# A change to a kernel

A Trainium2 kernel in Tile. Each change is traced through the code before it is run; then its result is given, and at the end why.

## The inputs

From the reference program:

~~~python
D_MODEL = 1024
BATCH = 1
SEQ = 1024
DEPTH = 2
DEC_BATCH = 8
DEC_SEQ = 16
PAST_LEN = 128
CHUNK = 64
N_LAYERS_A = DEPTH // 2
N_LAYERS_B = DEPTH - N_LAYERS_A
HEAD_DIM = 64
N_HEADS = D_MODEL // HEAD_DIM
N_KV_HEADS = 4
GROUP = N_HEADS // N_KV_HEADS
WINDOW_A = 128
LEFT_CHUNKS_A = WINDOW_A // CHUNK
LEFT_CHUNKS_B = 8
WINDOW_B = LEFT_CHUNKS_B * CHUNK
MAX_REL = 128
N_REL = 2 * MAX_REL + 1
D_FF = 4 * D_MODEL
EPS = 1e-6
NEG = -1e30
kernel_name = "yoco_chunk_stream_encoder_step"
_drawn_inputs = setup_inputs
def setup_inputs(seed: int = 0) -> dict:
    key = jax.random.key(seed)
    ks = jax.random.split(key, 24)
    nrm = lambda k, shape, scale: jax.random.normal(k, shape, jnp.float32) * scale
    len_a = min(WINDOW_A, PAST_LEN)
    len_b = min(WINDOW_B, PAST_LEN)
    qkv_w = (N_HEADS + 2 * N_KV_HEADS) * HEAD_DIM
    return {
        "x_prompt": nrm(ks[0], (BATCH, SEQ, D_MODEL), 1.0),
        "x_sample": nrm(ks[1], (DEC_BATCH, DEC_SEQ, D_MODEL), 1.0),
        "cache_k_a": nrm(ks[2], (N_LAYERS_A, DEC_BATCH, len_a, N_KV_HEADS, HEAD_DIM), 1.0),
        "cache_v_a": nrm(ks[3], (N_LAYERS_A, DEC_BATCH, len_a, N_KV_HEADS, HEAD_DIM), 1.0),
        "cache_k_b": nrm(ks[4], (DEC_BATCH, len_b, N_KV_HEADS, HEAD_DIM), 1.0),
        "cache_v_b": nrm(ks[5], (DEC_BATCH, len_b, N_KV_HEADS, HEAD_DIM), 1.0),
        "g_attn": 1.0 + nrm(ks[6], (DEPTH, D_MODEL), 0.05),
        "g_mlp": 1.0 + nrm(ks[7], (DEPTH, D_MODEL), 0.05),
        "w_qkv_a": nrm(ks[8], (N_LAYERS_A, D_MODEL, qkv_w), D_MODEL ** -0.5),
        "g_q_a": 1.0 + nrm(ks[9], (N_LAYERS_A, HEAD_DIM), 0.05),
        "g_k_a": 1.0 + nrm(ks[10], (N_LAYERS_A, HEAD_DIM), 0.05),
        "sink_a": nrm(ks[11], (N_LAYERS_A, N_HEADS), 0.5),
        "w_o_a": nrm(ks[12], (N_LAYERS_A, N_HEADS * HEAD_DIM, D_MODEL), (N_HEADS * HEAD_DIM) ** -0.5),
        "g_kv": 1.0 + nrm(ks[13], (D_MODEL,), 0.05),
        "w_kv": nrm(ks[14], (D_MODEL, 2 * N_KV_HEADS * HEAD_DIM), D_MODEL ** -0.5),
        "g_k_b": 1.0 + nrm(ks[15], (HEAD_DIM,), 0.05),
        "w_q_b": nrm(ks[16], (N_LAYERS_B, D_MODEL, N_HEADS * HEAD_DIM), D_MODEL ** -0.5),
        "g_q_b": 1.0 + nrm(ks[17], (N_LAYERS_B, HEAD_DIM), 0.05),
        "rel_bias_b": nrm(ks[18], (N_LAYERS_B, N_HEADS, N_REL), 0.5),
        "w_o_b": nrm(ks[19], (N_LAYERS_B, N_HEADS * HEAD_DIM, D_MODEL), (N_HEADS * HEAD_DIM) ** -0.5),
        "w_up": nrm(ks[20], (DEPTH, D_MODEL, D_FF), D_MODEL ** -0.5),
        "w_down": nrm(ks[21], (DEPTH, D_FF, D_MODEL), D_FF ** -0.5),
    }
def setup_inputs(seed=0):
    import zlib
    import numpy as np
    out = dict(_drawn_inputs(seed))
    spreads = {}
    factors = {'g_q_a': 4.268, 'g_q_b': 8.0, 'sink_a': 7.199}
    for name, (base, spread) in spreads.items():
        noise = np.random.default_rng([zlib.crc32(name.encode()), seed]).standard_normal(out[name].shape)
        drawn = base * np.exp(spread * noise) if base else spread * noise
        out[name] = __import__('jax').numpy.asarray(drawn.astype(out[name].dtype))
    for name, factor in factors.items():
        out[name] = (out[name] * factor).astype(out[name].dtype)
    return out
~~~

## The kernel

This version passes the check below. Parts that the changes do not touch are left out, as marked.

~~~python
from contextlib import ExitStack, nullcontext
import numpy as np
import concourse.bass as bass
import concourse.tile as tile
from concourse import mybir
F32 = mybir.dt.float32
F32R = mybir.dt.float32r
AF = mybir.ActivationFunctionType
ALU = mybir.AluOpType
AX = mybir.AxisListType
PE = mybir.EngineType.PE
P = 128
D = 1024
KC = D // P
NT = 8
# ... lines 16 to 22 left out
FB = 256
# ... lines 24 to 52 left out
C_SL = 544
C_SL2 = 560
C_ISL = 576
C_SLS = 592
C_W = 596
def shape_constants():
    c = np.zeros((P, C_W), np.float32)
    q = np.arange(P)[:, None]
    k = np.arange(2 * P)[None, :]
    ba = np.abs(q + P - k).astype(np.float32)
    ba[:64, 192:256] = BIG
    ba[64:, 0:64] = BIG
    c[:, C_BA : C_BA + 256] = ba
    sa = np.full((P, 288), BIG, np.float32)
    i = np.arange(16)
    for hh in range(4):
        for b in range(2):
            r = slice(hh * 32 + b * 16, hh * 32 + b * 16 + 16)
            sa[r, b * P : (b + 1) * P] = P + i[:, None] - np.arange(P)[None, :]
            sa[r, 256 + b * 16 : 256 + b * 16 + 16] = np.abs(i[:, None] - i[None, :])
    c[:, C_SA : C_SA + 288] = sa
    s = np.array(SLOPES, np.float32)
    c[:, C_SL : C_SL + H] = s
    c[:, C_SL2 : C_SL2 + H] = s * s / HD
    c[:, C_ISL : C_ISL + H] = 1.0 / s
    c[:, C_SLS : C_SLS + KV] = s.reshape(KV, G).T[np.arange(P) // 32]
    return c
def halves(t):
    return [t[:, 0:4], t[:, 4:8]]
class Build:
    def __init__(self, tc, ins, outs):
        self.tc = tc
        self.nc = tc.nc
        self.ins = ins
        self.outs = outs
# ... lines 88 to 93 stand in the diff
            pools[tag] = st.enter_context(
                self.tc.tile_pool(
                    name=f"ps_{name}_{tag}", bufs=bufs, space=bass.MemoryType.PSUM,
                    reuse_waits="tile",
                )
            )
        self.roles = {r: (pools[t], t) for r, t in roles.items()}
    def pool(self, st, name, bufs=1, side=None):
        return st.enter_context(
            self.tc.tile_pool(name=name, bufs=bufs, side=side, reuse_waits="tile")
        )
    def pad(self, st, name, n, side=None):
        self.pool(st, name, side=side).tile([P, n], F32, tag="pad", name="pad")
    def split(self, hi, lo, src, hi_eng="act", lo_eng="dve"):
        nc = self.nc
        if hi_eng == "act":
            a = nc.scalar.copy(hi, src)
        elif hi_eng == "pool":
            a = nc.gpsimd.tensor_copy(hi, src)
        else:
            a = nc.vector.tensor_copy(hi, src)
        e = nc.vector if lo_eng == "dve" else nc.gpsimd
        return a, e.tensor_tensor(lo, src, hi.bitcast(F32), ALU.subtract)
    def raw(self, shape):
        self.nraw += 1
        pool, tag = self.raws[self.nraw % len(self.raws)]
        return pool.tile(shape, F32, tag=tag, name=tag, bufs=2)
    def load_block(self, dst, w, n0, g, ks=range(0, KC, 2), act=False):
        nc = self.nc
        wr = w.rearrange("(k p) n -> p k n", p=P)
        for k0 in ks:
            raw = self.raw([P, 2, 512])
            nc.sync.dma_start(raw, wr[:, k0 : k0 + 2, n0 : n0 + 512])
            split = lambda k0=k0, raw=raw: self.split_g(
                dst[:, 0, k0 : k0 + 2, :], dst[:, 1, k0 : k0 + 2, :], raw, g, k0, act
# ... lines 129 to 133 left out
    def load_wo(self, dst, w, half, ks):
        for k in ks:
            raw = self.raw([P, D])
            r0 = (half * 4 + k) * P
            self.nc.sync.dma_start(raw, w[r0 : r0 + P, :])
            def split(k=k, raw=raw, paced=self.later is not None):
                a, _ = self.split(dst[:, 0, k, :], dst[:, 1, k, :], raw)
# ... lines 141 to 154 left out
    def split_g(self, hi, lo, raw, g, k0, act):
        nc = self.nc
        for k in range(raw.shape[1]):
            s = self.gcol[:, g * KC + k0 + k : g * KC + k0 + k + 1]
            if "g" in self.engs and not act:
                nc.gpsimd.tensor_scalar(hi[:, k], raw[:, k], s, 1.0, ALU.mult, ALU.mult)
            else:
                z = nc.scalar.activation(hi[:, k], raw[:, k], AF.Copy, scale=s)
                if act:
                    self.behind(self.lp, z)
            nc.vector.scalar_tensor_tensor(
                lo[:, k], raw[:, k], s, hi[:, k].bitcast(F32), ALU.mult, ALU.subtract
            )
    def wslot(self, kc=KC, n=512):
        self.nw += 1
        return self.wa[(self.nw + 1) % 2].tile([P, 2, kc, n], F32R, tag="w", name="w")
    def stats(self, small, junk, x, t):
        nc = self.nc
        ssq = small.tile([P, 1], F32, tag="xssq", name="xssq")
        nc.scalar.activation(junk, x, AF.Square, accum_out=ssq)
        nc.vector.tensor_scalar(self.vx[:, t : t + 1], ssq, 1.0 / D, EPS, ALU.mult, ALU.add)
# ... lines 176 to 190 left out
    def q_stage1(self, work, small, ps, t, nb, fold):
# ... lines 192 to 194 left out
        qr = work.tile([P, 8, HD], F32, tag="qr", name="qr", bufs=self.qrb)
# ... lines 196 to 210 left out
    def q_stage2(self, qpool, qr, t):
        pt = self.transpose_pairs(qr, 4)
        qT = qpool.tile([P, 2, G, P], F32R, tag="qT", name="qT", bufs=2)
# ... lines 214 to 233 left out
    def kv_stage1(self, work, small, ps, t, gk, gq8, gkq8, vst, v8, kout, vout):
        nc = self.nc
        ps3 = ps[:, 0:256].rearrange("p (h d) -> p h d", d=HD)
        kw = work.tile([P, 2, KV, HD], F32, tag="kw", name="kw")
# ... lines 238 to 262 left out
        return self.k_stack(work, kn, gq8 if kout is not None else gkq8)
    def k_stack(self, work, kn, gq8):
        nc = self.nc
        ks = work.tile([P, KV, HD], F32, tag="ks", name="ks")
# ... lines 267 to 294 left out
    def load_halves(self, layer, half, t, a, b, e=None):
# ... lines 296 to 302 left out
    def pv_store(self, apool, pv, dst, j):
        nc = self.nc
        t = apool.tile([P, 512], F32, tag="pvt", name="pvt", bufs=2)
# ... lines 306 to 311 left out
    def pv_out(self, apool, pv, oT, j):
        nc = self.nc
        t = apool.tile([64, 2, 2, P], F32, tag="pvt", name="pvt", bufs=1)
# ... lines 315 to 323 left out
    def score_a(self, apool, small, t, j, qT, probs):
        nc = self.nc
        t0 = max(0, t - 1)
        W = (t - t0 + 1) * P
# ... lines 328 to 331 left out
        p = apool.tile([P, G, 256], F32, tag="p", name="p", bufs=self.pb)
        for i2 in range(0, G, 2):
            s = self.psum("s", [P, 2, 256], "ps_s")
            for i in range(i2, i2 + 2):
                for v in range(2):
                    mv = self.KT[:, t0 : t + 1, j, v, :]
# ... lines 338 to 374 left out
    def score_b(self, apool, small, t, j, qT, probs):
        nc = self.nc
        t0 = max(0, t - 4)
        nk = t - t0 + 1
# ... lines 379 to 389 left out
        for i2 in range(0, G, 2):
# ... lines 391 to 396 left out
            for i in range(len(sf)):
                mm(sf[i], i2 + i, t0, nf)
            sn2 = self.psum("s", [P, 2, 256], "ps_sn")
            sn = [sn2[:, 0, 0:near], sn2[:, 1, 0:near]]
            for i in range(2):
                mm(sn[i], i2 + i, t0 + nf, nk - nf)
# ... lines 403 to 415 left out
            for i in range(2):
                h = i2 + i
                p = apool.tile([P, 640], F32, tag="p", name="p", bufs=self.pb)
# ... lines 419 to 438 left out
    def score_w(self, apool, small, t, j, qT, probs):
        nc = self.nc
        t0 = max(0, t - 4)
        nk = t - t0 + 1
# ... lines 443 to 447 left out
        for i2 in range(0, G, 2):
            sl = [self.psum("s", [P, 512], "ps_s")[:, 0:W] for _ in range(2)]
            for i in range(2):
                for v in range(2):
                    nc.tensor.matmul(
                        sl[i], qT[:, i2 + i, :], self.KT[:, t0 : t0 + nk, j, v, :],
# ... lines 454 to 466 left out
            for i in range(2):
                h = i2 + i
                p = apool.tile([P, 640], F32, tag="p", name="p", bufs=self.pb)
# ... lines 470 to 498 left out
        kb = up.tile([P, 288], F32R, tag="kb", name="kb")
# ... lines 500 to 554 left out
        pt2 = self.psum("u", [P, 3, P], "ps_utp")
        nc.tensor.transpose(pt2[:, 0, :], p[:, 0:128], self.ident)
        nc.tensor.transpose(pt2[:, 1, :], p[:, 128:256], self.ident)
        nc.tensor.transpose(pt2[:, 2, :], pn, self.ident)
        pts = up.tile([P, 3, P], F32, tag="pts", name="pts")
        nc.scalar.copy(pts, pt2)
        yield
        po = self.psum("u", [64, 2, 2, 32], "ps_uo")
        pof = po.rearrange("p a b q -> p (a b q)")
        nc.tensor.matmul(pof, vc[:, 0, :], pts[:, 0, :], start=True, stop=False)
        nc.tensor.matmul(pof, vc[:, 1, :], pts[:, 1, :], start=False, stop=False)
        nc.tensor.matmul(pof, v8[:, j * HD : j * HD + HD], pts[:, 2, :], start=False, stop=True)
        so = up.tile([P, 2, 32], F32, tag="so", name="so")
        for par in range(2):
            nc.scalar.copy(so[par * 64 : par * 64 + 64], po[:, :, par, :])
        nc.sync.dma_start(
            self.oTd[layer][j // 2][ST][:, 0, 2 * (j % 2) : 2 * (j % 2) + 2, bp * 32 : bp * 32 + 32], so
        )
    def load_gvec(self, pool, g, tag, mul=None):
        t = pool.tile([P, HD], F32, tag=tag, name=tag)
        self.nc.sync.dma_start(t, g.partition_broadcast(P))
        if mul is not None:
            self.nc.vector.tensor_scalar(t, t, mul, None, ALU.mult)
        return t
    def x_in(self, t):
        return self.xp_in[t * P : (t + 1) * P, :] if t < NT else self.xs_in
    def norm(self, small, junk, x):
        nc = self.nc
        ssq = small.tile([P, 1], F32, tag="mssq", name="mssq")
        nc.scalar.activation(junk, x, AF.Square, accum_out=ssq)
        ms = small.tile([P, 1], F32, tag="mms", name="mms")
        nc.vector.tensor_scalar(ms, ssq, 1.0 / D, EPS, ALU.mult, ALU.add)
        rs = small.tile([P, 1], F32, tag="mrs", name="mrs")
        nc.gpsimd.tensor_tensor(rs, ms, self.mhalf[:, 0:1], ALU.pow)
        return nc.vector.scalar_tensor_tensor(x, x, rs, self.gb, ALU.mult, ALU.mult)
# ... lines 590 to 596 stand in the diff
            lo, hi = slice(0, 512), slice(512, 1024)
            def O(t, z):
                if t in self.kept:
                    xs[t] = self.kept[t]
                    return
# ... lines 602 to 608 stand in the diff
                with self.tc.high_priority(WO_PRIO) if len(osp) < 2 else nullcontext():
                    load_o(t, z)
            def load_o(t, z):
                o = work.tile([P, 4, P], F32, tag=f"o{z}", name="o")
                oh = work.tile([P, 4, P], F32R, tag=f"oh{z}", name="oh")
                ol = work.tile([P, 4, P], F32R, tag=f"ol{z}", name="ol")
                self.last = oh.bitcast(F32)
                self.load_halves(layer, 1, t, o, lambda: self.last, nc.vector)
                self.split(oh, ol, o)
                osp[t] = oh, ol
            def M(t):
                x = xs[t]
                for n in range(2) if t not in self.wo_done else ():
                    nn = slice(n * 512, n * 512 + 512)
                    ps = self.psum("m", [P, 512], "ps_wo")
                    self.wo_proj(ps, *osp[t], wo, nn)
                    nc.vector.tensor_tensor(x[:, nn], ps, x[:, nn], ALU.add)
# ... lines 626 to 632 stand in the diff
                    nc.tensor.transpose(ps[:, k, :], src[:, k * P : (k + 1) * P], self.ident)
                self.split(dst[0][:, d, c], dst[1][:, d, c], ps)
            def S(i):
                x1, x2 = xs[i], xs[i + NT // 2]
                s = self.sums() if i else self.sums0
                tt = nc.gpsimd.tensor_tensor
                tt(s[0], x2[:, lo], x2[:, hi], ALU.add)
                tt(s[1], s[0], x1[:, lo], ALU.subtract)
                tt(s[2], x1[:, lo], x2[:, lo], ALU.subtract)
                tt(s[3], x1[:, hi], s[1], ALU.subtract)
                return [x1[:, lo], x1[:, hi], x2[:, hi], *s]
            def T(i, src):
                c = slice(i * P, i * P + P)
                for p in (0, 1, 2, 3, 4, 5, 6):
                    turn(src[p], sx[p], c, slice(0, 4))
# ... lines 648 to 659 stand in the diff
                for f in pend:
                    f()
                pend = []
                if t == ST:
                    def sample():
                        for h in range(2):
                            turn(xs[ST][:, h * 512 : h * 512 + 512], x8, slice(0, P), slice(4 * h, 4 * h + 4))
                    pend.append(sample)
                elif (t + 4) % NT in ready:
                    i = t % 4
                    T(i, S(i))
            for f in pend:
                f()
    def combos(self, a11, a12, a21, a22, s):
        tt = self.nc.vector.tensor_tensor
        tt(s[0], a21, a22, ALU.add)
        tt(s[1], s[0], a11, ALU.subtract)
        tt(s[3], a12, s[1], ALU.subtract)
        tt(s[2], a11, a21, ALU.subtract)
    def mm3(self, ps, ah, al, bh, bl, first, last):
        mm = self.nc.tensor.matmul
        a = mm(ps, ah, bh, start=first, stop=False, skip_group_check=True)
        mm(ps, ah, bl, start=False, stop=False, skip_group_check=True)
        return a, mm(ps, al, bh, start=False, stop=last, skip_group_check=True)
    def behind(self, a, b):
        self.tc.add_manual_dep(b.ins, a.ins.name, AFTER, reason="order")
    def follow(self, a, b):
        if self.pe is not None:
            self.behind(self.pe, a)
        self.pe = b
    def up_pools(self, st, layer):
        sx = [None] * 8
        for p in (6, 2, 3, 5, 7, 4, 1, 0):
            pool = self.pool(st, f"h{p}_{layer}", side="right")
            shape = [P, KC, P] if p == 7 else [P, 4, NT // 2 * P]
            sx[p] = [pool.tile(shape, F32R, tag=f"sx{v}", name="sx") for v in range(2)]
        qp = self.pool(st, f"uq{layer}", side="right")
        rp = self.pool(st, f"ur{layer}", side="right")
        return sx[:7], sx[7], (qp, rp)
    def up_raw(self, layer, pools, b):
        rp = pools[1]
        wu = self.ins["w_up"][layer].rearrange("(h k p) n -> h p k n", h=2, p=P)
        raw = []
        for h in range(2):
            r = rp.tile([P, 4, FB], F32, tag="r", name="ru", bufs=3)
            self.nc.sync.dma_start(r, wu[h, :, :, b * FB : (b + 1) * FB])
            raw.append(r)
        return raw
    def mlp_up(self, layer, sx, x8, rp, raw0):
        nc = self.nc
        tt = nc.vector.tensor_tensor
        with ExitStack() as st:
            self.psum_pools(
# ... lines 713 to 720 stand in the diff
            hp = self.pool(st, f"uh{layer}")
            def weights(b):
                raw = self.up_raw(layer, rp, b) if b else raw0
                quad = []
                for h in range(2):
                    q = [
                        take(f"q{b % 2}{v}") if h else rp[0].tile([P, 4, FB], F32R, tag=f"q{v}", name="wq")
                        for v in range(2)
                    ]
                    self.split(q[0], q[1], raw[h])
                    quad.append(q)
                b11, b12 = raw[0][:, :, 0:P], raw[0][:, :, P:FB]
                b21, b22 = raw[1][:, :, 0:P], raw[1][:, :, P:FB]
                t = b11, b22, b12, b21
                tt(t[0], b12, b11, ALU.subtract)
                tt(t[2], b22, b12, ALU.subtract)
                tt(t[1], b22, t[0], ALU.subtract)
                tt(t[3], b21, t[1], ALU.subtract)
                ts = [None] * 4
                for n in (1, 2, 0, 3):
                    w = take(f"t{b % 2}{n}")
                    self.split(w[:, 0], w[:, 1], t[n])
                    ts[n] = w[:, 0], w[:, 1]
                q = lambda h, n: [quad[h][v][:, :, n * P : n * P + P] for v in range(2)]
                return quad, [q(0, 0), q(1, 0), q(1, 1), ts[3], ts[0], ts[1], ts[2]]
            def act(t, src):
                a = nc.scalar.activation(t, src, AF.Relu)
                nc.scalar.activation(t, t, AF.Square)
                return a
            def sample(eh, quad):
                s8 = self.psum("s", [P, FB], "ps_s8")
                z = []
                for h in range(2):
                    for k in range(4):
                        kk = h * 4 + k
# ... lines 756 to 811 left out
            def wtile(tag):
                return home[tag].tile([P, 4, FB] if tag[0] == "q" else [P, 2, 4, P], F32R, tag=tag, name="w")
            new = {t: wtile(t) for tags in groups for t in tags}
            take = lambda tag: new.pop(tag) if tag in new else wtile(tag)
            self.pe = None
            for b in range(NFB):
                quad, ws = weights(b)
                eh = [hp.tile([P, 3 * 3 * P], F32, tag="h", name="h", bufs=7) for _ in range(2)]
# ... lines 820 to 827 left out
                else:
                    self.forms_odd(b // 2, even + eh, hp.tile([P, 3 * 3 * P], F32, tag="h", name="ht", bufs=7))
# ... lines 830 to 883 left out
    def mlp_down(self, layer, out):
# ... lines 885 to 887 left out
        with ExitStack() as st:
            self.psum_pools(st, f"dn{layer}", dict(z=(2, 1), c=(6, 1)), dict(c="c"))
            kinds = dict(
                a=([P, 2, 4, 3 * P], F32R), w=([P, 2, 4, 512], F32R), r=([P, 4, 512], F32),
                s=([P, 4, 512], F32), x=([P, D], F32),
                o=([P, 3, 512], F32),
            )
            homes, slots, xs = {}, {}, {}
# ... lines 896 to 970 left out
            def split_w(n):
                if n < total:
                    w = ws[n] = take(f"w{n % 2}")
                    low[n].append(self.split(w[:, 0], w[:, 1], src.pop(n))[1])
            def split_h(n):
                if n < total:
                    a = aa[n]
                    low[n] = [self.split(a[:, 0], a[:, 1], a[:, 1].bitcast(F32))[1]]
            low, total_of = {}, {}
            banks = None
# ... lines 981 to 983 left out
            def start_x(n):
                for o in X_AT[layer].get(n, ()):
                    opened[o] = n
                    for t in PARTS[o // 2]:
                        if t not in xs:
                            xs[t] = take(f"x{t}")
                        if o == HELD:
                            load(xs[t][:, N[o % 2]], self.xd[t][:, N[o % 2]])
            def store_x(o, t):
                if o == HELD and o in opened:
                    nc.sync.dma_start(out(t)[:, N[1]], xs[t][:, N[1]])
                elif o // 2 and last[o // 2] == n:
                    nc.gpsimd.dma_start(self.xd[t], xs[t], accum_op=ALU.add)
# ... lines 997 to 1017 left out
            self.behind(self.marks[-1], low[0][1])
            for z in (*low[0], total_of.get(1)):
# ... lines 1020 to 1022 left out
            for n, (s, p, g, first, final, reads, _) in enumerate(seq):
# ... lines 1024 to 1032 left out
                for z in low.get(n + 1, ()):
                    chain(z)
                if first:
                    banks = [self.psum("c", [P, 512], "ps_c") for _ in range(3)]
                a, w = aa.pop(n), ws.pop(n)
                adds, whole = {}, {}
                for o, v in reads:
                    if o not in opened:
                        if n > max(last[1:]) + 1:
                            adds[o] = [xs[t][:, N[o % 2]] for t in PARTS[2]]
# ... lines 1043 to 1047 left out
                for i in range(3):
# ... lines 1049 to 1051 left out
                    z = [
                        self.mm3(
                            banks[i], a[:, 0, k, c], a[:, 1, k, c], w[:, 0, k], w[:, 1, k],
# ... lines 1055 to 1059 left out
                    for o, v in reads:
                        if o in adds:
                            nc.scalar.activation(adds[o][i], banks[i], AF.Copy, scale=float(v))
# ... lines 1063 to 1067 left out
                        x = xs[t][:, N[o % 2]]
                        if opened[o] is not None and o != HELD:
                            nc.scalar.activation(x, banks[i], AF.Copy, scale=float(v))
# ... lines 1071 to 1073 left out
                        chain(tt(x, x, banks[i], ALU.add if v > 0 else ALU.subtract))
# ... lines 1075 to 1127 left out
    def prep_gains(self):
        nc, I = self.nc, self.ins
        with ExitStack() as st:
            self.psum_pools(st, "pg", dict(m=(1, 1)), dict(m="m"))
# ... lines 1132 to 1149 left out
    def run(self):
# ... lines 1151 to 1157 left out
        self.order = list(range(NT)) + [ST]
        self.out_order = [0, 1, ST] + list(range(2, NT))
        with ExitStack() as top:
            cp = self.pool(top, "const")
            self.pad(top, "edge", 104, "right")
            dp = top.enter_context(tc.tile_pool(name="dram", bufs=1, space=bass.MemoryType.DRAM))
# ... lines 1164 to 1168 left out
            self.identr = cp.tile([P, P], F32R, tag="identr", name="identr")
            nc.vector.tensor_copy(self.identr, eye)
            self.ident = self.identr.bitcast(F32)
            self.mhalf = const([P, 8], "mhalf")
            nc.vector.memset(self.mhalf, -0.5)
            self.gcol = const([P, 5 * KC], "gcol")
            self.vx = const([P, NTILE], "vx")
            self.ex = const([P, NTILE], "ex")
            self.rx = const([P, NTILE], "rx")
            self.ivx = const([P, NTILE], "ivx")
            def dram(shape, name):
                return dp.tile(shape, F32, tag=name, name=name)
            self.oTd = [
                [
                    [dram([P, 2 if t < NT and CFG[l]["o2"] else 1, 4, P], f"oTd{l}_{b}_{t}")
                     for t in range(NTILE)]
                    for b in range(2)
                ]
                for l in range(2)
            ]
            self.xp = [dram([3, P, D], f"xp{i}") for i in range(3)]
            self.xd = {t: self.xp[i][n] for i in range(3) for n, t in enumerate(PARTS[i])}
            self.hTd = [dram([P, 2, KC, P], f"hTd{t}") for t in range(NTILE)]
            self.hd = [dram([P, RANK, 4, 3 * P], f"hd{n}") for n in range(2)]
            self.qT8d = [[dram([P, 512], f"qT8d{l}_{j}") for j in range(KV)] for l in range(2)]
            self.o2 = [c["o2"] for c in CFG]
            self.kT8d = [dram([P, KV, P], f"kT8d{l}") for l in range(2)]
            self.prep_gains()
            flat = lambda a: a.rearrange("b s h d -> (b s) (h d)")
            self.kv_out = [
                {7: (flat(nka_p[0]), flat(nva_p[0])), ST: (flat(nka_s[0]), flat(nva_s[0]))},
                {t: tuple(flat(a)[(t - 4) * P : (t - 3) * P, :] for a in (nkb_p, nvb_p))
                 for t in range(4, NT)},
            ]
            self.kv_out[1][ST] = flat(nkb_s), flat(nvb_s)
            y = lambda t: y_pf[t * P : (t + 1) * P, :] if t < NT else y_sf
            for layer in range(2):
                with ExitStack() as st:
                    low = st.enter_context(ExitStack())
                    self.rawp = self.pool(low, f"raw{layer}", 2)
                    self.wa = [self.pool(low, f"wa{layer}")]
                    self.nw = 0
                    keep = self.pool(low, f"keep{layer}")
                    self.gb = keep.tile([P, D], F32, tag="gb", name="gb")
                    self.sums = lambda: [
                        keep.tile([P, 512], F32, tag=f"s{n}", name="s") for n in range(4)
                    ]
                    self.sums0 = self.sums()
                    self.kept = {}
                    with ExitStack() as more:
                        self.wa.append(self.pool(more, f"wb{layer}"))
                        wo = self.attention(layer)
                    sx, x8, rp = self.up_pools(st, layer)
                    raw0 = self.up_raw(layer, rp, 0)
                    self.wo_phase(layer, sx, x8, wo)
                    low.close()
                    self.mlp_up(layer, sx, x8, rp, raw0)
                self.mlp_down(layer, y if layer else lambda t: self.xd[t])
    def sinks(self, ring):
        nc, I = self.nc, self.ins
        self.cst = ring.tile([P, C_W], F32, tag="cst", name="cst")
        nc.sync.dma_start(self.cst, I["consts"])
        self.sink = ring.tile([P, H], F32, tag="sink", name="sink")
        nc.sync.dma_start(self.sink, I["sink_a"][0].partition_broadcast(P))
        self.usink = ring.tile([P, H], F32, tag="usink", name="usink")
        nc.vector.tensor_tensor(self.usink, self.sink, self.cst[:, C_ISL : C_ISL + H], ALU.mult)
        nc.vector.tensor_scalar(self.usink, self.usink, -1.0, None, ALU.mult)
        self.ssink = ring.tile([P, KV], F32, tag="ssink", name="ssink")
        sk = I["sink_a"][0]
        for i in range(G):
            nc.sync.dma_start(
                self.ssink[i * 32 : i * 32 + 32, :],
                sk[i : i + 13 : 4].partition_broadcast(32),
            )
        self.nslope = ring.tile([P, KV], F32, tag="nslope", name="nslope")
        nc.vector.tensor_scalar(self.nslope, self.cst[:, C_SLS : C_SLS + KV], -1.0, None, ALU.mult)
        self.susink = ring.tile([P, KV], F32, tag="susink", name="susink")
        rsl = ring.tile([P, KV], F32, tag="rsl", name="rsl")
        nc.vector.reciprocal(rsl, self.nslope)
        nc.vector.tensor_tensor(self.susink, self.ssink, rsl, ALU.mult)
    def attention(self, layer):
        nc, I = self.nc, self.ins
        A = layer == 0
        if A:
# ... lines 1253 to 1264 left out
        psp = () if A else cfg["psp"]
        self.engs = cfg["eng"]
        self.later = None
        with ExitStack() as st:
            roles = dict(s="s", m="m", n=cfg["n"], q=cfg["q"], t="g", v="g", u="g", x="s")
            roles = {r: tag if tag in cfg["banks"] else "g" for r, tag in roles.items()}
            self.psum_pools(st, f"at{layer}", cfg["banks"], roles)
            small = self.pool(st, f"sm{layer}", 4 if A else 3)
            self.pad(st, f"smpad{layer}", 32 if A else 256)
            hpool = self.pool(st, f"ht{layer}")
            work = self.pool(st, f"work{layer}")
            ring = self.pool(st, f"ring{layer}")
            self.pad(st, f"ringpad{layer}", 168 if A else 64)
# ... lines 1278 to 1280 left out
            self.scratch = lambda s, d, n: work.tile(s, d, tag="scr", name=n, bufs=2)
# ... lines 1282 to 1285 left out
            self.raws = [(self.rawp, "raw")]
# ... lines 1287 to 1292 left out
            second = cfg["second"]
            hts, qTs, qss, kss, probs, oTs, xr = {}, {}, {}, {}, {}, {}, {}
            x_src = self.x_in if A else lambda t: self.xd[t]
            def X(t):
                if A:
                    xr[t] = work.tile([P, D], F32, tag="x", name="x", bufs=2)
                elif t == ST:
                    nb = cfg["bias_bufs"]
                    x = ring.tile([P, G, 256], F32, tag="biasB", name="x", bufs=nb)
                    xr[t] = x.rearrange("p g k -> p (g k)")
                else:
                    xr[t] = self.rawp.tile([P, D], F32, tag="raw", name="x")
                nc.sync.dma_start(xr[t], x_src(t))
            def N(t, at="h"):
# ... lines 1307 to 1311 left out
                elif at == "p" and A:
                    hh = apool.tile([P, 2, 4, P], F32R, tag="p", name="hh", bufs=cfg["p_bufs"])
                    hl = apool.tile([P, 2, 4, P], F32R, tag="p", name="hl", bufs=cfg["p_bufs"])
# ... lines 1315 to 1318 left out
                else:
                    n = cfg["p_bufs"]
                    hh = [apool.tile([P, 4, P], F32R, tag="p", name="hh", bufs=n) for _ in range(2)]
                    hl = [apool.tile([P, 4, P], F32R, tag="p", name="hl", bufs=n) for _ in range(2)]
                self.transpose_x(x, hh, hl)
                self.stats(small, self.scratch([P, D], mybir.dt.bfloat16, "junk"), x, t)
                self.token_scales(t, True)
                hts[t] = hh, hl
                if at == "h" and t and not (t == NT - 1 == second[0]):
# ... lines 1328 to 1333 left out
            def R(t):
                if t == NT - 1 == second[0]:
                    return
                if A and t == ST:
                    hh = work.tile([P, 2, 4, P], F32R, tag="x", name="hh", bufs=2)
                    hl = work.tile([P, 2, 4, P], F32R, tag="x", name="hl", bufs=2)
# ... lines 1340 to 1355 left out
            def K1(t, role="m"):
                def done(ps):
                    ko, vo = self.kv_out[layer].get(t, (None, None))
                    vst, v = (self.VS[:, t], None) if t < NT else (None, v8)
                    kss[t] = self.kv_stage1(work, small, ps, t, gk, gq8, gkq8, vst, v, ko, vo)
                return chunks(t, lambda: wkv, done, role)
            def K2(t):
                if t < NT:
                    self.k_transpose(kss.pop(t), [self.KT[:, t, :, v] for v in range(2)])
                else:
                    kt8 = self.rawp.tile([P, KV, P], F32R, tag="raw", name="kt8")
                    self.k_transpose(kss.pop(t), [kt8])
                    nc.sync.dma_start(self.kT8d[layer], kt8.bitcast(F32))
            def Q1(t, nb, role="m"):
                def done(ps):
                    qss[t] = self.q_stage1(work, small, ps, t, nb, A)
# ... lines 1372 to 1378 left out
            def kts(g):
                t, j = groups[g]
                t0 = max(0, t - (1 if A else 4))
                p = probs.pop((t, j))
                if A:
# ... lines 1384 to 1386 left out
                n = t - t0 + 1
                return [(get(kt), self.VS[:, t0 + kt, j, :], kt == 0, kt == n - 1) for kt in range(n)]
            def S():
                for g, (t, j) in enumerate(groups):
                    if not A and g in (15, 16):
                        bias_b(g - 13)
                    f = self.score_a if A else self.score_b
                    if not A and self.sb and t in (2, 3):
# ... lines 1395 to 1398 left out
            def O(g, pv):
                t, j = groups[g]
                if self.o2[layer]:
                    self.pv_store(apool, pv, self.oTd[layer][j // 2][t], j)
                    return
                if j % 2 == 0:
                    oTs[t] = work.tile([P, 4, P], F32, tag="oT", name="oT")
                self.pv_out(apool, pv, oTs[t], j)
                if j % 2 == 1:
                    nc.sync.dma_start(self.oTd[layer][j // 2][t][:, 0], oTs[t])
            def V(g, fills=()):
# ... lines 1410 to 1434 left out
                O(g, pv)
# ... lines 1436 to 1441 left out
            def WO(t, half):
# ... lines 1443 to 1445 left out
                if kind == 0:
                    oh = work.tile([P, 4, P], F32R, tag="ks", name="oh")
                    ol = work.tile([P, 4, P], F32R, tag="kw", name="ol")
                elif kind == 1:
                    oh = work.tile([P, 4, P], F32R, tag="qr", name="oh", bufs=self.qrb)
                    ol = work.tile([P, 4, P], F32R, tag="qr", name="ol", bufs=self.qrb)
# ... lines 1452 to 1454 left out
                self.split(oh, ol, o, "pool" if "O" in self.engs else "act", "pool" if "o" in self.engs else "dve")
                home = cfg["xt"].get(("AB"[half], t))
                if home == "x":
                    xt = work.tile([P, D], F32, tag="x", name="xo", bufs=2)
                elif home in ("hh", "hl"):
                    xt = hpool.tile([P, D], F32, tag=home, name="xo")
                else:
                    xt = self.rawp.tile([P, D], F32, tag="raw", name="xo")
                if home == "keep":
# ... lines 1464 to 1466 left out
                def chunk(i):
# ... lines 1468 to 1472 left out
                    self.wo_proj(ps, oh, ol, wo[half], nn, [k])
# ... lines 1474 to 1478 left out
            def bias_b(j):
                b = ring.tile([P, G, 256], F32, tag="biasB", name="biasB", bufs=cfg["bias_bufs"])
# ... lines 1481 to 1486 left out
            groups = [(t, j) for b in range(2) for t in (second if b else range(NT)) for j in (2 * b, 2 * b + 1)]
            wq = {}
            wkv = self.wslot()
            if A:
# ... lines 1491 to 1520 left out
            if A:
# ... lines 1522 to 1535 left out
            if A:
# ... lines 1537 to 1570 left out
            order = st.enter_context(ExitStack())
            if cfg["order"]:
                order.enter_context(self.tc.manual_schedule(engines=cfg["order"]))
# ... lines 1574 to 1576 left out
            def prefetch(g):
                for c, t in plan.get(g, ()):
                    if c in "AB":
                        pre[c, t] = WO(t, "AB".index(c))
            def work_of(g):
                f = []
                for c, t in plan.get(g, ()):
# ... lines 1584 to 1587 left out
            plan = cfg["plan"]
            wo = [None, None]
# ... lines 1590 to 1598 left out
            def load(n, i):
                if n == 0:
                    if i == 0:
                        wq[1] = self.wslot()
                    if 2 not in psp:
                        self.load_block(wq[1], wq_src, 512, gq, [2 * i], A)
                    else:
                        self.load_split(wq[1], 2, [2 * i, 2 * i + 1])
                else:
                    if i == 0:
                        wo[n - 1] = self.wslot(4, 1024)
                    if n + 2 not in psp:
                        self.load_wo(wo[n - 1], wo_src, n - 1, [i])
                    else:
                        self.load_split(wo[n - 1], n + 2, [i])
            def settle(f):
                late, self.later = self.later, [] if A else None
                for i, z in enumerate(late or ()):
                    f.insert(len(f) * i // len(late) + i, z)
            if A:
                self.later = []
            for s in range(2 * NT):
# ... lines 1621 to 1642 left out
                elif s == 6:
                    R(second[1] if A else ST)
                elif n < 2 * NT:
                    R(second[n - NT])
# ... lines 1647 to 1650 left out
                if q < 2 * NT:
                    f.insert(cfg["q2"], lambda: Q2(second[q - NT] if q >= NT else q, q // NT))
# ... lines 1653 to 1656 left out
                if s == 4 and A:
                    R(ST)
                if s == 6 and not A:
                    R(second[1])
                loads(2 * s + 1)
                u_prev = u
            self.later = None
            run(work_of(32))
            self.wo_done = {t for g in plan for c, t in plan[g] if c == "B"}
            for _ in u_prev:
                pass
            for xt in self.kept.values():
                n = self.norm(small, self.scratch([P, D], mybir.dt.bfloat16, "junk"), xt)
                self.behind(self.mark, n)
            order.close()
        return wo[1]
def make_plan(tail, second):
    plan = {}
    for s in range(2 * NT):
        if s + 2 < NT:
            plan[2 * s] = [("Q", s + 2)]
        elif s + 2 < 2 * NT:
            plan[2 * s] = [("R", second[s + 2 - NT])]
        if s + 3 < NT:
            plan[2 * s + 1] = [("K", s + 3)]
    plan[13] = [("R", ST)]
    plan.update(tail)
    return plan
SECOND = [[7, 0, 4, 1, 5, 2, 6, 3], list(range(NT))]
WO_PRIO = 600
AFTER = mybir.DependencyInfo(mybir.DependencyClass.NoSync, mybir.DependencyReason.DATA)
EARLY = (300, 150, 110, 90)
DOWN_HOME = (
    "s1", "r0", "o0", "+512", "s0", "o1", "+512", "r3", "x5", "x6", "x7", "bias", "r4", "r5", "+384", "x8", "x0", "x2", "+640",
    "a0", "x1", "x3", "x4", "r6", "a1", "a2", "w0", "w1", "r7", "r8", "r9", "r10",
)
TAIL = 6
LATER = 3
AHEAD = 3
X_AT = ({1: (4, 5), 12: (2, 3)}, {1: (4, 5), 12: (2, 3), 33: (1,)})
HELD = 1
WO_ORDER = [[0, 4, 1, 5, 2, 6, 7, 3, ST], [0, 4, 1, 5, 6, 2, 7, 3, ST]]
# ... lines 1699 to 1705 stand in the diff
_INS = [
    "x_prompt", "x_sample", "cache_k_a", "cache_v_a", "cache_k_b", "cache_v_b",
    "g_attn", "g_mlp", "w_qkv_a", "g_q_a", "g_k_a", "sink_a", "w_o_a",
    "g_kv", "w_kv", "g_k_b", "w_q_b", "g_q_b", "rel_bias_b", "w_o_b", "w_up", "w_down",
]
_OUTS = [
    ((1, 1024, 1024), "float32"),
    ((8, 16, 1024), "float32"),
    ((1, 1, 128, 4, 64), "float32"),
    ((1, 1, 128, 4, 64), "float32"),
    ((1, 512, 4, 64), "float32"),
    ((1, 512, 4, 64), "float32"),
    ((1, 8, 16, 4, 64), "float32"),
    ((1, 8, 16, 4, 64), "float32"),
    ((8, 16, 4, 64), "float32"),
    ((8, 16, 4, 64), "float32"),
]
def kernel(**inputs):
    import concourse.bacc as bacc
    from concourse.bass_utils import run_bass_kernel_spmd
    nc = bacc.Bacc("TRN2", target_bir_lowering=False, num_devices=1, dynamic_dma_scratch_size=2048)
    arrays, ins = {}, {}
    given = {n: np.ascontiguousarray(inputs[n]) for n in _INS}
    given["consts"] = shape_constants()
    given["eye"] = np.eye(P, dtype=np.float32)
    for name, a in given.items():
        arrays[f"in_{name}"] = a
        ins[name] = nc.dram_tensor(
            f"in_{name}", a.shape, mybir.dt.from_np(a.dtype), kind="ExternalInput"
        ).ap()
    outs = []
    for i, (shape, dtype) in enumerate(_OUTS):
        dt = mybir.dt.from_np(np.dtype(dtype))
        outs.append(nc.dram_tensor(f"out_{i}", shape, dt, kind="ExternalOutput").ap())
    with tile.TileContext(nc, **TC_KW) as tc:
        Build(tc, ins, outs).run()
    r = run_bass_kernel_spmd(nc, [arrays], core_ids=[0])
    return tuple(r.results[0][f"out_{i}"] for i in range(len(_OUTS)))
~~~

## The check

Each version is built for the chip and then run in the instruction-level simulator with its race detector on. The run must end, and the outputs must be finite and agree with the reference within bounds. A version can fail by a data race, a semaphore race, a deadlock, NaN or inf, wrong values, a read of memory that it has not written, or a refusal by the build. The simulator fills memory that was never written with NaN and refuses most reads of bytes that still belong to an earlier tile. Tile gives a tile its slot at its first write; tiles of one tag take their slots in the order in which the code first writes them, while other ready work may be reordered; a deadlock over slots is found when the kernel is built.

## Change 1, to the kernel above

~~~diff
--- before.py
+++ after.py
@@ -88,6 +88,9 @@
     def psum(self, role, shape, name):
         pool, tag = self.roles[role]
         return pool.tile(shape, F32, tag=tag, name=name)
+    def psum_junk(self):
+        pool, tag = self.roles["j"]
+        return pool.tile([P, D], mybir.dt.bfloat16, tag=tag, name="junk")
     def psum_pools(self, st, name, banks, roles):
         pools = {}
         for tag, (bufs, _) in banks.items():
@@ -590,7 +593,7 @@
     def wo_phase(self, layer, sx, x8, wo):
         nc = self.nc
         with ExitStack() as st:
-            self.psum_pools(st, f"wo{layer}", dict(m=(4, 1), g=(3, 1)), dict(m="m", n="g"))
+            self.psum_pools(st, f"wo{layer}", dict(m=(4, 1), g=(3, 1), j=(1, 1)), dict(m="m", n="g", j="j"))
             work = self.pool(st, f"wow{layer}")
             small = self.pool(st, f"wosm{layer}", 2)
             osp, xs = {}, {}
@@ -602,7 +605,7 @@
                 if len(xs) % 5 < 2:
                     xs[t] = self.rawp.tile([P, D], F32, tag="raw", name="x")
                 else:
-                    xs[t] = work.tile([P, D], F32, tag="x", name="x", bufs=3)
+                    xs[t] = work.tile([P, D], F32, tag="x", name="x", bufs=3 if layer else 2)
                 nc.sync.dma_start(xs[t], self.xd[t])
                 if t in self.wo_done:
                     return
@@ -626,7 +629,7 @@
                 if t not in self.wo_done:
                     nc.scalar.dma_start(self.xd[t], x)
                 if t not in self.kept:
-                    self.norm(small, work.tile([P, D], mybir.dt.bfloat16, tag="junk", name="junk"), x)
+                    self.norm(small, self.psum_junk(), x)
             def turn(src, dst, c, d):
                 ps = self.psum("n", [P, 4, P], "ps_n")
                 for k in range(4):
@@ -648,12 +651,13 @@
             order = WO_ORDER[layer]
             ready, pend = set(), []
             z = 0
+            zs = 1 if layer else 2
             for t in order[:2]:
-                O(t, z % 2)
+                O(t, z % zs)
                 z += t not in self.wo_done
             for n, t in enumerate(order):
                 if n + 2 < NTILE:
-                    O(order[n + 2], z % 2)
+                    O(order[n + 2], z % zs)
                     z += order[n + 2] not in self.wo_done
                 M(t)
                 ready.add(t)
@@ -713,8 +717,8 @@
                 st, f"up{layer}", dict(x=(2, 1), z=(2, 1), y=(2, 1), s=(1, 1), t=(1, 1)),
                 dict(x="x", y="y", z="z", s="s", t="t"),
             )
-            groups = [[f"t0{n}" for n in (1, 2, 0, 3)] + ["q00", "q01"], ["t11", "t12"], ["t10", "t13"], ["q10", "q11"]]
-            home = {}
+            groups = [[f"t0{n}" for n in (1, 2, 0, 3)], ["t11", "t12"], ["t10", "t13"], ["q10", "q11"]]
+            home = dict(q00=rp[0], q01=rp[0])
             for n, tags in enumerate(groups):
                 wp = self.pool(st, f"uw{n}_{layer}")
                 home.update((t, wp) for t in tags)
@@ -1699,7 +1703,7 @@
 CFG = [
     dict(banks=dict(g=(5, 1), s=(2, 1), m=(1, 1)), q_bufs=4, order={}, second=SECOND[0], plan=make_plan({15: [('A', 0)], 17: [('A', 1)], 19: [('A', 2)], 21: [('A', 3)], 23: [('A', 4)], 25: [('A', 5)], 30: [('A', 7)], 31: [('A', 6)], 32: [('A', 8), ('B', 0), ('B', 4), ('B', 7)]}, SECOND[0]),
         la=3, prio=0, xt={('A', 8): 'x', ('B', 7): 'x', ('B', 0): 'keep', ('B', 4): 'keep'}, late=0, eng='cgu', k2=3, q2=9, lead=3, sf=0, up=(99, 2, 0, 3), ld=((9, 9, 10, 10), (11, 11, 12, 13), (26, 27, 28, 29)), n='g', q='g', qrb=1, np=3, bias_bufs=3, p_bufs=3, psp=(), wr='mmmm', wt=(0, 0, 2, 0, 2, 2, 0, 0, 2), rx=1, kd=1, o2=0, sb=0),
-    dict(banks=dict(g=(4, 1), s=(3, 1), m=(1, 1)), q_bufs=4, order={}, second=SECOND[1], plan=make_plan({15: [('A', 0)], 17: [('A', 1)], 19: [('A', 2)], 21: [('A', 3)], 23: [('A', 4)], 25: [('A', 5)], 27: [('A', 8)], 28: [('A', 7)], 29: [('A', 6)], 31: [('B', 0), ('B', 4), ('B', 1)], 32: [('B', 5)]}, SECOND[1]),
+    dict(banks=dict(g=(4, 1), s=(3, 1), m=(1, 1)), q_bufs=4, order={}, second=SECOND[1], plan=make_plan({15: [('A', 0)], 17: [('A', 1)], 19: [('A', 2)], 21: [('A', 3)], 23: [('A', 4)], 25: [('A', 5)], 27: [('A', 8)], 28: [('A', 7)], 29: [('A', 6)], 31: [('B', 0), ('B', 4), ('B', 1)], 32: [('B', 5), ('B', 2), ('B', 3)]}, SECOND[1]),
         la=2, prio=1000, xt={('B', 0): 'keep', ('B', 4): 'keep', ('B', 1): 'hh', ('B', 5): 'hl', ('B', 2): 'hh', ('B', 3): 'hl'}, late=0, eng='Ogu', k2=3, q2=6, lead=9, sf=0, up=(4, 2, 0, 99), ld=((11, 11, 11, 11), (11, 11, 11, 11), (26, 27, 28, 29)), n='g', q='g', qrb=2, np=2, bias_bufs=2, p_bufs=10, psp=(), wr='mmmm', wt=(0, 0, 0, 1, 1, 1, 1, 1, 2), rx=0, kd=1, o2=1, sb=3),
 ]
 TC_KW = dict(schedule_with_timeline_sim=True)
~~~

### Trace

1. The hunks in order.
 - A new method `psum_junk` makes a `[P, D]` bfloat16 tile in the pool of role `j`.
 - `wo_phase` adds a PSUM tag `j` with one bank.
 - Tag `x` of `wow` falls to 2 buffers in layer 0.
 - `norm` in `M` gets the PSUM tile instead of the SBUF `junk`.
 - `zs` makes the `o/oh/ol` tags one set in layer 1 and two in layer 0.
 - `mlp_up` moves `q00`, `q01` out of pool `uw0` into `rp[0]`.
 - Layer 1's plan at 32 gains `('B', 2)` and `('B', 3)`.

2. PSUM count in `wo_phase`: m 4 + g 3 + j 1 = 8 banks of 2 KiB. The junk tile has 1024 × 2 = 2048 bytes per partition, exactly one bank. The role is found through `self.roles["j"]`, set by the same `psum_pools` call. The kept tiles' `norm` in `attention` still uses `self.scratch`, so no call of `psum_junk` comes without its role. Capacity and name are in order.

3. Is the new operand legal for its engine and memory? In `norm` the writer is `nc.scalar.activation(junk, x, AF.Square, accum_out=ssq)`. ScalarE now writes bfloat16 elements to a PSUM address. The Trainium skill's PSUM page states that a ScalarE or VectorE write starting in PSUM must have a 4-byte dtype. It is an assert of the ISA headers on the start address, and the compiler back end's verifier checks the same. The page lets a narrow write reach the chip only where its offset is held in a register. Here the tile is a pool tile used whole, with no register in its address, so the address is static.

4. Could the write be excused because nothing reads `junk`? The bytes are indeed discarded; `ssq` is a separate F32 tile in SBUF. On values alone, the mangled halves of PSUM words would not reach `ms` or `rs`. The rule, however, is about the operand, not the use of its data. It stays open against the build.

5. Is the write reached? Layer 0 has `kept` = {0, 4}, so `M(1)` calls `norm` with the junk tile, then `M(5)`, `M(2)`, and so on to `ST`. It is emitted at trace time in both layers on every schedule.

6. Layer 0, `x` with two buffers, order 0, 4, 1, 5, 2, 6, 7, 3, ST. Lengths of `xs` give: 0 and 4 kept, 1, 5, 2 on `x`, 6, 7 on `raw`, 3, ST on `x`. Tile 2 needs the slot of tile 1 or of tile 5, both last read in `S(1)` and `T(1)` at `t == 5`. Of the `x` tiles those read 1 and 5 only, both already slotted. Tile 3 takes the other of the two, freed at the same point. ST takes the slot of 2, freed by `T(2)` at `t == 6`. No slot waits on a later one, and a load that waits need not hold ready work back.

7. Layer 1, order 0, 4, 1, 5, 6, 2, 7, 3, ST. `wo_done` becomes {0, 4, 1, 5, 2, 3}, so only 6, 7 and ST load `o`. `O(7)` is written at n = 4 before `M(6)`, and its `oh` shares the single slot with tile 6. `M(6)` needs `osp[6]`, `xs[6]` and a bank of `m`; none needs tile 7's `oh`. The release follows tile 6's matmuls and tile 7 then proceeds. ST follows 7 in the same way. This costs overlap but forms no cycle.

8. `x` in layer 1 keeps 3 slots: 1, 5, 6, then 3 after 1 and ST after 5; `T(1)` at n = 3 frees both. `raw` serves 2 and 7 after the kept 0 and 4, which end in `T(0)`.

9. The added WO work: `xt` names `('B', 2): 'hh'` and `('B', 3): 'hl'`. Tile 1 used `hh`, tile 5 uses `hl`; a `[P, D]` F32 tile is 4 KiB. `wt[2] = 0` gives `ks`/`kw`; `wt[3] = 1` gives two `qr` slots, as does tile 5. Tile 3 waits for tile 5's matmuls. `work_of(32)` runs after all groups, and `A` for 2 and 3 stands at 19 and 21. The store and load lines of `WO` are left out, so nothing is claimed for them.

10. `mlp_up`: `take("q00")` no longer finds the tag in `new` and falls to `wtile`, whose `home["q00"]` is `rp[0]`, the `uq` pool. The shape is `[P, 4, FB]` because the tag begins with `q`. The tags `q0`, `q1` there differ from `q00`, `q01`. Each is written by `self.split` before `quad` is read. This closes.

11. Space in layer 0's `wo_phase`, per partition: raw 8192, wa 32768, keep 4096 + 8192 = 12288, `wow` 12288 + 8192 = 20480. The `h` pools hold 7 × 16384 + 8192 = 122880, `uq` 16384, `ur` 12288. The sum is 225280. Seen constants, the edge pad of 416 and small tiles add about 1.5 KiB, near 226850. Against 229376 less the 2048 scratch, 227328, about 0.5 KiB remains. Constants in lines 1164 to 1168 are left out, so the total cannot be closed in bytes. Layer 1 has 2 KiB more room.

12. Weighing. Slots, names and values hold in the printed lines, and space is tight without a shown overflow. The bfloat16 ScalarE write to a static PSUM address is certain on every schedule, and the stated rule has the build refuse it before any simulation. The doubt is whether this build applies that verifier; if it does not, the discarded data would let the version pass. The forecast is a refusal by the build.

Verdict before the run: the build refuses it (chance of passing: 40 in 100).

### Result

The version was refused by the build.

~~~text
ValueError: Not enough space for pool "wosm0" with 0.1875 kb per partition, max_allocated=0 in MemoryType.SB. There was 0 kb per partition left
  Pool allocated at kernel.py:105
  line 1745, in kernel: Build(tc, ins, outs).run()
  line 1164, in run: with ExitStack() as top:
~~~

## Why change 1 failed

Another version passed the same check. Against the failing version (the hunks that bear on the fault; 4 others are left out):

~~~diff
--- before.py
+++ after.py
@@ -605,7 +602,7 @@
                 if len(xs) % 5 < 2:
                     xs[t] = self.rawp.tile([P, D], F32, tag="raw", name="x")
                 else:
-                    xs[t] = work.tile([P, D], F32, tag="x", name="x", bufs=3 if layer else 2)
+                    xs[t] = work.tile([P, D], F32, tag="x", name="x", bufs=3)
                 nc.sync.dma_start(xs[t], self.xd[t])
                 if t in self.wo_done:
                     return
@@ -629,7 +626,7 @@
                 if t not in self.wo_done:
                     nc.scalar.dma_start(self.xd[t], x)
                 if t not in self.kept:
-                    self.norm(small, self.psum_junk(), x)
+                    self.norm(small, work.tile([P, D], mybir.dt.bfloat16, tag="junk", name="junk"), x)
             def turn(src, dst, c, d):
                 ps = self.psum("n", [P, 4, P], "ps_n")
                 for k in range(4):
@@ -717,8 +713,8 @@
                 st, f"up{layer}", dict(x=(2, 1), z=(2, 1), y=(2, 1), s=(1, 1), t=(1, 1)),
                 dict(x="x", y="y", z="z", s="s", t="t"),
             )
-            groups = [[f"t0{n}" for n in (1, 2, 0, 3)], ["t11", "t12"], ["t10", "t13"], ["q10", "q11"]]
-            home = dict(q00=rp[0], q01=rp[0])
+            groups = [[f"t0{n}" for n in (1, 2, 0, 3)] + ["q00", "q01"], ["t11", "t12"], ["t10", "t13"], ["q10", "q11"]]
+            home = {}
             for n, tags in enumerate(groups):
                 wp = self.pool(st, f"uw{n}_{layer}")
                 home.update((t, wp) for t in tags)
~~~

The message reports that SBUF is full when layer 0's `wosm0` is placed. `sx, x8, rp = self.up_pools(st, layer)` opens `uq0` before `self.wo_phase(layer, sx, x8, wo)`, so every tag of that pool occupies space throughout `wo_phase`, even one first used in `mlp_up`.

`home = dict(q00=rp[0], q01=rp[0])` adds two `[P, 4, FB]` tiles of 4 × 256 × 4 = 4096 bytes, so `uq0` grows from 8192 to 16384. On the other side, `wow0` gives up one `x` buffer (4096) and `junk` (2048), together 6144. Layer 0 therefore grows by 2048 bytes.

The large pools then take 225280 bytes, against 223232 before, and constants and pads come on top. `wosm0` asks for 0.1875 kb (three tags, two buffers, 32 bytes each) and finds 0 kb.

The repair puts `q00` and `q01` back into `uw0`, opened after `low.close()`. That takes 8192 bytes out of `wo_phase`, a real cure. `bufs=3` and the SBUF `junk` return 6144. The deciding rule, that space runs out over pools open together, comes from the message; the lifetimes come from the code.

On a chip. The build refuses this version, so no program exists and nothing reaches a chip.

The trace in hindsight. A refusal was reached by a wrong cause: step 12 rests on step 3's bfloat16 write to PSUM, which the message never mentions. That rule is a skill page's; whether this build enforces it is not run, and the passing version no longer makes that write. Step 12's other branch, that the version would pass without that verifier, is false: the lack of space refuses it either way.

Step 11 held the real place. Its large-pool sum, 225280, recounts correctly and includes the grown `uq`. False there: "about 0.5 KiB remains"; the message gives 0 kb left before `wosm0`. The step itself marked the constants in left-out lines as unclosed, and those decide the last bytes.

Step 9 leans on left-out `WO` lines for how `wt` is looked up. The printed hunks do not show whether the passing version keeps the longer plan at 32, so that doubt stays open.

To carry over. When a tile moves into a pool opened earlier, charge its bytes to every phase during which that pool is open and set them against what those phases gave up; here 8192 against 6144. If the total ends within about 1 KiB of the limit with constants unseen, treat the growth itself as the leading risk.
